# Staging of attention output rows for the pooling phase, and the load order on the sync queue around the hand-over

A Trainium2 kernel in raw Bass, reviewed for correctness before it was run.

## The reference

~~~python
import math
import jax, jax.numpy as jnp
from jax import lax
import numpy as np
D_MODEL = 1024
BATCH = 1
SEQ = 2048
DEPTH = 2
N_MIXERS = 2
N_GLA = (DEPTH + 1) // 2
N_POOL = DEPTH // 2
GLA_HEADS = 4
GLA_KD = D_MODEL // 2
GLA_VD = D_MODEL
GLA_DK = GLA_KD // GLA_HEADS
GLA_DV = GLA_VD // GLA_HEADS
GLA_GATE_RANK = 16
GLA_GATE_NORMALIZER = 16.0
GLA_CHUNK = 64
GLA_IN = 2 * GLA_KD + 2 * GLA_VD + GLA_GATE_RANK
POOL_EXPAND = 2
POOL_WIDTH = POOL_EXPAND * D_MODEL
POOL_WINDOWS = (2, 4, 8, 16)
POOL_GROUPS = len(POOL_WINDOWS)
POOL_GW = POOL_WIDTH // POOL_GROUPS
DEEPNORM_ALPHA = (2.0 * DEPTH) ** 0.25
DEEPNORM_BETA = (8.0 * DEPTH) ** -0.25
LN_EPS = 1e-5
RMS_EPS = 1e-6
kernel_name = "gla_pool_interleaved_deepnorm"
def _layernorm(x, g, b):
    xf = x.astype(jnp.float32)
    mu = jnp.mean(xf, axis=-1, keepdims=True)
    var = jnp.mean(jnp.square(xf - mu), axis=-1, keepdims=True)
    y = (xf - mu) * lax.rsqrt(var + LN_EPS) * g.astype(jnp.float32) + b.astype(jnp.float32)
    return y.astype(x.dtype)
def _gla_mixer(x, w_in, w_gk, b_gk, norm_w, w_out):
    B, T, _ = x.shape
    nc = T // GLA_CHUNK
    h = (x @ w_in).astype(jnp.float32)
    q, k, v, g, lr = jnp.split(
        h, [GLA_KD, 2 * GLA_KD, 2 * GLA_KD + GLA_VD, 2 * GLA_KD + 2 * GLA_VD], axis=-1)
    gk = jax.nn.log_sigmoid(lr @ w_gk.astype(jnp.float32) + b_gk.astype(jnp.float32))
    gk = gk / GLA_GATE_NORMALIZER
    def heads(t, dh):
        return t.reshape(B, nc, GLA_CHUNK, GLA_HEADS, dh).transpose(0, 3, 1, 2, 4)
    q = heads(q, GLA_DK) * (GLA_DK ** -0.5)
    k = heads(k, GLA_DK)
    v = heads(v, GLA_DV)
    gk = heads(gk, GLA_DK)
    bcum = jnp.cumsum(gk, axis=-2)
    b_last = bcum[..., -1:, :]
    qe = q * jnp.exp(bcum)
    ke = k * jnp.exp(-bcum)
    kd = k * jnp.exp(b_last - bcum)
    mask = jnp.tril(jnp.ones((GLA_CHUNK, GLA_CHUNK), dtype=bool))
    scores = jnp.einsum('bhncd,bhnsd->bhncs', qe, ke)
    scores = jnp.where(mask, scores, 0.0)
    o_intra = jnp.einsum('bhncs,bhnsv->bhncv', scores, v)
    kv = jnp.einsum('bhncd,bhncv->bhndv', kd, v)
    decay = jnp.exp(b_last[..., 0, :])
    def step(S, inp):
        dec, kvc = inp
        return dec[..., None] * S + kvc, S
    S0 = jnp.zeros((B, GLA_HEADS, GLA_DK, GLA_DV), jnp.float32)
    _, S_prev = lax.scan(step, S0, (jnp.moveaxis(decay, 2, 0), jnp.moveaxis(kv, 2, 0)))
    S_prev = jnp.moveaxis(S_prev, 0, 2)
    o = o_intra + jnp.einsum('bhncd,bhndv->bhncv', qe, S_prev)
    o = o.transpose(0, 2, 3, 1, 4).reshape(B, T, GLA_HEADS, GLA_DV)
    o = o * lax.rsqrt(jnp.mean(jnp.square(o), axis=-1, keepdims=True) + RMS_EPS)
    o = o * norm_w.astype(jnp.float32)
    o = o.reshape(B, T, GLA_VD) * jax.nn.silu(g)
    return o.astype(x.dtype) @ w_out
def _pool_mixer(x, w_in, w_grp, b_grp, scale, w_out):
    B, T, _ = x.shape
    h = x @ w_in
    u, z = jnp.split(h, [POOL_WIDTH], axis=-1)
    u = u.astype(jnp.float32).reshape(B, T, POOL_GROUPS, POOL_GW)
    cs = jnp.cumsum(u, axis=1)
    pos = jnp.arange(1, T + 1, dtype=jnp.float32)
    pooled = []
    for gi, w in enumerate(POOL_WINDOWS):
        cs_g = cs[:, :, gi]
        lag = jnp.pad(cs_g, ((0, 0), (w, 0), (0, 0)))[:, :T]
        cnt = jnp.minimum(pos, float(w))[None, :, None]
        pooled.append((cs_g - lag) / cnt)
    p = jnp.stack(pooled, axis=2) - u
    m = jnp.einsum('btgc,gcd->btgd', p, w_grp.astype(jnp.float32)) + b_grp.astype(jnp.float32)
    m = m.reshape(B, T, POOL_WIDTH) * scale.astype(jnp.float32)
    y = m * jax.nn.silu(z.astype(jnp.float32))
    return y.astype(x.dtype) @ w_out
def setup_inputs(seed: int = 0) -> dict:
    key = jax.random.key(seed)
    ks = jax.random.split(key, 16)
    f32 = jnp.float32
    nrm = lambda k, s, sc: (jax.random.normal(k, s, f32) * sc)
    return {
        "x": jax.random.normal(ks[0], (BATCH, SEQ, D_MODEL), f32),
        "gla_w_in": nrm(ks[1], (N_GLA, D_MODEL, GLA_IN), D_MODEL ** -0.5),
        "gla_w_gk": nrm(ks[2], (N_GLA, GLA_GATE_RANK, GLA_KD), GLA_GATE_RANK ** -0.5),
        "gla_b_gk": nrm(ks[3], (N_GLA, GLA_KD), 0.02),
        "gla_norm_w": 1.0 + nrm(ks[4], (N_GLA, GLA_DV), 0.02),
        "gla_w_out": nrm(ks[5], (N_GLA, GLA_VD, D_MODEL), GLA_VD ** -0.5 * DEEPNORM_BETA),
        "pool_w_in": nrm(ks[6], (N_POOL, D_MODEL, 2 * POOL_WIDTH), D_MODEL ** -0.5),
        "pool_w_grp": nrm(ks[7], (N_POOL, POOL_GROUPS, POOL_GW, POOL_GW), POOL_GW ** -0.5),
        "pool_b_grp": nrm(ks[8], (N_POOL, POOL_GROUPS, POOL_GW), 0.02),
        "pool_scale": 1.0 + nrm(ks[9], (N_POOL, POOL_WIDTH), 0.02),
        "pool_w_out": nrm(ks[10], (N_POOL, POOL_WIDTH, D_MODEL), POOL_WIDTH ** -0.5 * DEEPNORM_BETA),
        "ln_g": 1.0 + nrm(ks[11], (DEPTH, D_MODEL), 0.02),
        "ln_b": nrm(ks[12], (DEPTH, D_MODEL), 0.02),
    }
def reference(x, gla_w_in, gla_w_gk, gla_b_gk, gla_norm_w, gla_w_out,
              pool_w_in, pool_w_grp, pool_b_grp, pool_scale, pool_w_out, ln_g, ln_b):
    for i in range(DEPTH):
        j = i // N_MIXERS
        if i % N_MIXERS == 0:
            y = _gla_mixer(x, gla_w_in[j], gla_w_gk[j], gla_b_gk[j], gla_norm_w[j], gla_w_out[j])
        else:
            y = _pool_mixer(x, pool_w_in[j], pool_w_grp[j], pool_b_grp[j], pool_scale[j], pool_w_out[j])
        x = _layernorm(DEEPNORM_ALPHA * x + y, ln_g[i], ln_b[i])
    return x
_drawn_inputs = setup_inputs
def setup_inputs(seed=0):
    import zlib
    import numpy as np
    out = dict(_drawn_inputs(seed))
    spreads = {}
    factors = {'gla_b_gk': 8.0, 'gla_norm_w': 8.0, 'pool_b_grp': 8.0, 'pool_scale': 8.0}
    for name, (base, spread) in spreads.items():
        noise = np.random.default_rng([zlib.crc32(name.encode()), seed]).standard_normal(out[name].shape)
        drawn = base * np.exp(spread * noise) if base else spread * noise
        out[name] = __import__('jax').numpy.asarray(drawn.astype(out[name].dtype))
    for name, factor in factors.items():
        out[name] = (out[name] * factor).astype(out[name].dtype)
    return out
~~~

## The kernel before

This version passed the check below.

Parts that the change does not touch are left out, as marked.

~~~python
import concourse.bass as bass
from concourse import mybir
from contextlib import ExitStack
F32 = mybir.dt.float32
F32R = mybir.dt.float32r
I32 = mybir.dt.int32
ALU = mybir.AluOpType
ACT = mybir.ActivationFunctionType
ds = bass.ds
P = 128
SEQ = 2048
D = 1024
KT = D // P
HEADS = 4
DK = 128
DV = 256
CHUNK = 64
GATE_RANK = 16
GATE_NORMALIZER = 16.0
NT = SEQ // P
BLK = 512
NB = SEQ // BLK
KD = HEADS * DK
VD = HEADS * DV
POOL_W = 2048
WINDOWS = (2, 4, 8, 16)
GROUPS = len(WINDOWS)
GW = POOL_W // GROUPS
GT = GW // P
MT = POOL_W // P
PAD = max(WINDOWS)
ALPHA = 4.0 ** 0.25
LN_EPS = 1e-5
RMS_EPS = 1e-6
SBUF_START, SBUF_END = 16512, 229344
PRODUCTS = 7
HALF_K = KT // 2
ORDER = (1, 5, 6, 2, 7, 3, 4)
DMA = 16
class Program:
    ROWS = 2
    QKV_LOADS = 5
    def __init__(self, nc, ctx, a):
        self.nc, self.at, self.a = nc, SBUF_START, a
        sems = lambda name, n: [ctx.enter_context(nc.semaphore(f"{name}{i}")) for i in range(n)]
        self.ps = ctx.enter_context(nc.psum_tensor("banks", [P, 8, BLK], F32))
        scratch = lambda name, shape: nc.dram_tensor(name, shape, F32).ap()
# ... lines 48 to 56 left out
        self.partial = scratch("partial", [SEQ, D])
        self.ident = self.place("ident", [P, P])
        self.correct = self.place("correct", [P, GROUPS, PAD])
        self.b_grp = self.place("b_grp", [P, MT])
        self.scale = self.place("scale", [P, MT])
        self.score_carrier = self.place("score_carrier", [P, 1])
        self.stats_carrier = self.place("stats_carrier", [P, 1])
        self.eps_rms = self.place("eps_rms", [P, 1])
        self.eps_ln = self.place("eps_ln", [P, 1])
        self.mix_at = self.at
        self.mean_w = self.place("mean_w", [P, P], F32R)
        self.mask = self.place("mask", [P, HEADS, P])
        self.keep = self.place("keep", [P, BLK])
        self.decay = self.place("decay", [P, HEADS, SEQ // CHUNK])
        self.b_gk = self.place("b_gk", [P, HEADS])
        self.norm_w = self.place("norm_w", [P, DV // P])
        self.ln_at = self.at
        self.ln_g, self.ln_b = self.place("a_ln_g", [P, D]), self.place("a_ln_b", [P, D])
        self.out_hi_at, self.at = self.at, self.at + KT * D * 4
        self.out_lo_at = self.at
        self.out_raw = self.place("a_w_raw", [P, KT, D])
        self.out_loaded, self.ln_loaded = sems("out_loaded", KT // 2), sems("ln_loaded", 1)[0]
        self.at = self.ln_at
        self.b_hi, self.b_lo, self.b_raw = {}, {}, {}
        for j in ORDER:
# ... lines 82 to 136 left out
    def load_qkv(self, sp, t, s):
        sp.dma_start(self.q[s][:, :, 0:P], self.q_tiles[ds(t, 1), :, :].rearrange("o p (h c) -> (o p) h c", c=P)
                     ).then_inc(self.qkv_loaded[s], DMA)
        for dst, src in ((self.k, self.k_tiles), (self.k2, self.k2_tiles), (self.kn, self.kn_tiles),
                         (self.v, self.v_tiles)):
            sp.dma_start(dst[s][:], src[ds(t, 1), :, :].rearrange("o p c -> (o p) c")).then_inc(self.qkv_loaded[s], DMA)
    def load_pair(self, sp, raw, m, s):
        z_src = self.a["pool_w_in"][0].rearrange("(k p) c -> p k c", p=P)
        sp.dma_start(raw[:, 0:KT, :], self.w_fused[m]).then_inc(self.pair_loaded[s], DMA)
        sp.dma_start(raw[:, KT:2 * KT, :], z_src[:, :, m * P + POOL_W:(m + 1) * P + POOL_W]
                     ).then_inc(self.pair_loaded[s], DMA)
    def load_out_rows(self, sp, n):
        src = self.a["gla_w_out"][0].rearrange("(k p) c -> p k c", p=P)
        sp.dma_start(self.out_raw[:, 2 * n:2 * n + 2, :], src[:, 2 * n:2 * n + 2, :]).then_inc(self.out_loaded[n], DMA)
# ... lines 151 to 157 left out
def prepare(nc, p, a):
    IN, ROWS = 4, 2
    V_LOADS = {1: (0, 0), 7: (0, BLK), 3: (HALF_K, BLK), 2: (HALF_K, 0)}
    V_LOADS_AT = {6: 1, 8: 7, 11: 3, 14: 2}
    V_PARTS = {1: 4, 7: 8, 5: 12, 3: 12, 6: 16, 2: 16, 4: 16}
    FIRST_PART = 18
    PAIR_AT = 23
    OUT_LAG = 2
# ... lines 166 to 177 left out
    with ExitStack():
        held = []
        def sem(name):
            held.append(nc.alloc_semaphore("p_" + name))
# ... lines 182 to 197 left out
        TILES = GROUPS * KT
        SPLIT_AT = 2
# ... lines 200 to 215 left out
        with nc.Block() as block:
            @block.sync
            def _(sp):
                def load_in(n):
                    if n >= IN:
                        sp.wait_ge(turned, n - IN + 1)
                    sp.dma_start(w_in[n % IN][:], src_in[n % KT, :, n // KT * GW:(n // KT + 1) * GW]
                                 ).then_inc(in_loaded[n % IN], DMA)
                def load_x(t):
                    if t >= ROWS:
                        sp.wait_ge(x_turned, t - ROWS + 1)
                    first = p.x_tile(t) * P
                    sp.dma_start(rows[t % ROWS][:], a["x"][0][first:first + P, :]).then_inc(rows_loaded[t % ROWS], DMA)
                def store_x(t):
                    sp.wait_ge(x_copied, t + 1)
# ... lines 231 to 242 left out
                def load_grp(g):
                    for c in range(GT):
                        if g:
                            sp.wait_ge(g_lo, (g - 1) * GT + c + 1)
                        sp.dma_start(w_grp[:, c, :], src_grp[:, g, c, :]).then_inc(grp_loaded[c], DMA)
                def store(n):
# ... lines 249 to 275 left out
            def _(pool):
# ... lines 277 to 303 left out
                a11, a12, a21, a22 = (r[:, q * HALF_K:(q + 1) * HALF_K, :] for q in range(4))
                pool.wait_ge(g_lo, GROUPS * GT)
                pool.wait_ge(p.in_loaded[0], 2 * DMA)
                nc.gpsimd.tensor_tensor(s1[:], a21, a22, ALU.add).then_inc(w_summed, 1)
# ... lines 308 to 313 left out
            def _(pe):
# ... lines 315 to 332 left out
                for n in range(TILES):
# ... lines 334 to 341 left out
                    for c in range(GT):
                        if n % KT == 0:
                            pe.wait_ge(g_lo, g * GT + c + 1)
                        last = split_product(nc, out_ps[n % 2], t_hi[n % 2][:, c, :], t_lo[n % 2][:, c, :],
                                             grp_hi[g % 2][:, c, :], grp_lo[g % 2][:, c, :], c == 0, c == GT - 1)
                    last.then_inc(multiplied, 1)
            @block.scalar
            def _(act):
# ... lines 350 to 359 left out
                for n in range(TILES):
# ... lines 361 to 378 left out
                    if n >= FIRST_PART:
                        j, rows = part(n)
                        act.wait_ge(b_summed, V_PARTS[j])
                        nc.scalar.activation(p.b_hi[j][:, rows, :], p.b_raw[j][:, rows, :], ACT.Copy).then_inc(b_hi_done, 1)
                for n in range(TILES - OUT_LAG, TILES):
                    copy_out(n)
            @block.vector
            def _(dve):
                def grp_part(g, c):
                    dve.wait_ge(g_hi, g * GT + c + 1)
                    nc.vector.tensor_tensor(grp_lo[g % 2][:, c, :], w_grp[:, c, :], grp_hi[g % 2][:, c, :].bitcast(F32),
                                            ALU.subtract).then_inc(g_lo, 1)
# ... lines 391 to 406 left out
        for s in held:
            nc.gpsimd.sem_clear(s)
            nc.release_semaphore(s)
def project(nc, p, a):
    V_STEPS = NT // 2
    EPOCH = V_STEPS
    STEPS = 3 * EPOCH
    UNITS = (("g", 0), ("g", 1), ("qk", 0), ("qk", 1), ("g", 2), ("qk", 2), ("qk", 3), ("g", 3))
    STEP_OF = {unit: r for r, unit in enumerate(UNITS)}
    HALF = SEQ // 2
    HALF_CHUNKS = HALF // CHUNK
    POS = {j: n for n, j in enumerate(ORDER)}
    PAIR_ROWS = 2 * GATE_RANK
    RANK_ROWS = 3 * PAIR_ROWS
    GATE_AT = {0: (1, 1), 1: (3, 3), 2: (5, 0), 3: (6, 4)}
    ABS_AT = {0: (1, 1), 1: (3, 3), 2: (5, 0), 3: (6, 4)}
    LN_AT = {0: (1, 2), 1: (3, 4), 2: (5, 1), 3: (6, 5)}
    SUB_AT = {0: (1, 3), 1: (3, 5), 2: (5, 2), 3: (7, -1)}
    SCAN_AT = {0: (1, 5), 1: (4, -1), 2: (5, 4), 3: (7, 0)}
    EXPS_AT = {0: (2, 0), 1: (4, 0), 2: (5, 5), 3: (7, 1)}
    ENDS_AT = {0: (2, 1), 1: (4, 1), 2: (6, -1), 3: (7, 2)}
    ENDS_EXP_AT = {0: (2, 2), 1: (4, 2), 2: (6, 0), 3: (7, 2)}
    Q_AT = {0: (3, -1), 1: (4, 2), 2: (6, -1), 3: (7, 2)}
    KEYS_AT = {0: ((3, -1), (2, 5)), 1: ((4, 3), (4, 4)), 2: ((6, 1), (6, 0)), 3: ((7, 3), (7, 5))}
    TURN_KEYS_AT = {0: (3, 2), 1: (4, 6), 2: (6, 3), 3: (8, 2), 7: (7, 6)}
    COPY_KEYS_AT = {0: (3, 2), 1: (5, -1), 2: (6, 3), 3: (8, 2), 7: (8, -1)}
    GK_PART_AT = {0: (0, 3), 1: (2, 3), 2: (4, 3), 3: (5, 3)}
    SILU_AT = {0: (1, 4), 1: (2, 4), 2: (5, 2), 3: (8, 5)}
    NORM_AT = {0: (2, -1), 1: (3, 1), 2: (6, 2), 3: (9, -1)}
    LATE_P5 = (STEP_OF["qk", 1], STEP_OF["qk", 3])
    LAST = 2 * HEADS - 1
    NATIVE = (5, 6)
    TURN_HI = {0: (0, 3), 1: (0, 4), 2: (0, 5), 3: (1, -1), 4: (1, 0), 5: (1, 3), 6: (1, 5)}
    TURN_LO = {0: (0, 4), 1: (0, 5), 2: (1, -1), 3: (1, 0), 4: (1, 1), 5: (1, 5), 6: (2, 1)}
# ... lines 441 to 479 left out
    def sem(name):
        held.append(nc.alloc_semaphore("h_" + name))
# ... lines 482 to 499 left out
    MAIN, ALT = 0, 1
# ... lines 501 to 544 left out
    CHAINED = 3
    def keys_due(i, n):
        return [(m, o) for o in range(2) for m in due({h: at[o] for h, at in KEYS_AT.items()}, i, n)]
    with nc.Block() as block:
        @block.sync
        def _(sp):
            def load_pair(i):
                if i < V_STEPS:
                    p.load_x_pair(sp, raws[i % 2], i)
                    return
                for b in range(2):
                    sp.dma_start(raws[i % 2][:, b * KT:(b + 1) * KT, :], w_src[:, :, column(i, b):column(i, b) + P]
                                 ).then_inc(pair_loaded[i % 2], DMA)
            def load_x(e, n):
                sp.wait_ge(product_mm, 7 * (e * EPOCH - 1) + n + 1)
                sp.dma_start(x_raw[ORDER[n]][:], p.x_in[e - 1, (0, 1, 3, 7, 4, 5, 6)[ORDER[n] - 1]]
# ... lines 561 to 568 left out
            def load_rows(u):
                if u > KT:
                    sp.wait_ge(x_turned, u - KT)
                first = p.x_tile(u) * P
                sp.dma_start(rows[:], a["x"][0][first:first + P, :]).then_inc(rows_loaded, DMA)
            def store_x(u):
                sp.wait_ge(x_copied, u - KT + 1)
# ... lines 576 to 1183 left out
    for s in held:
        nc.gpsimd.sem_clear(s)
        nc.release_semaphore(s)
def attend_and_norm(nc, p, a, phase):
# ... lines 1188 to 1215 left out
    res = p.place("a_res", [P, D])
    stats = p.place("a_stats", [P, 2, 6])
    moments = p.place("a_moments", [P, 2])
    rstd = p.place("a_rstd", [P, 1])
    shift = p.place("a_shift", [P, 1])
    tile_decay = p.place("a_tile_decay", [P, HEADS, NT])
    out = [p.place(f"a_out{s}", [P, D]) for s in range(2)]
    p.out_end = p.at
    p.at = p.mix_raw_at
    v_hi0, v_lo0, v_hi1, v_lo1 = (p.place(f"a_v_{n}", [P, VD], F32R) for n in ("hi0", "lo0", "hi1", "lo1"))
    v_hi, v_lo = [v_hi0, v_hi1], [v_lo0, v_lo1]
    p.at = p.out_end
    stage_rows = p.place("a_stage_rows", [P, 2, 2 * P])
    assert p.at <= p.mix_raw_at
    stage_a, stage_b, stage_t = p.stage_a, p.stage_b, p.stage_t
    sem = lambda name: phase.enter_context(nc.semaphore("a_" + name))
    st_rows, st_turned, st_copied, st_sum, st_stored = (
        sem(n) for n in ("st_rows", "st_turned", "st_copied", "st_sum", "st_stored"))
    summed_squares = sem("summed_squares")
    g_loaded, x_loaded = ([sem(f"{n}{s}") for s in range(2)] for n in ("g_loaded", "x_loaded"))
    out_stored = p.x1_stored
    (w_hi_done, w_lo_done, zeroed, scored, masked, kv_mm, states, o_mm, squared, summed, rms_mid, rms_done, o_read,
     gated_done, o_hi_done, o_lo_done, y_mm, y_read, stats_done, moments_done, rstd_done, shifted, normed,
     out_done, kv_hi_done, kv_lo_done, sum_hi_done, sum_lo_done) = (
        sem(n) for n in (
            "w_hi_done", "w_lo_done", "zeroed", "scored", "masked", "kv_mm", "states", "o_mm", "squared", "summed",
            "rms_mid", "rms_done", "o_read", "gated_done", "o_hi_done", "o_lo_done", "y_mm", "y_read", "stats_done",
            "moments_done", "rstd_done", "shifted", "normed", "out_done", "kv_hi_done",
            "kv_lo_done", "sum_hi_done", "sum_lo_done"))
    score_ps = p.ps[:, 0, :]
    o_ps = p.ps[:, 1:3, :].rearrange("p b c -> p (b c)")
    kv_ps = p.ps[:, 3:5, :].rearrange("p b c -> p (b c)")
    sum_ps = p.ps[:, 5, :]
    y_ps = [p.ps[:, 6 + half, :] for half in range(2)]
    LAG, TAIL = 2, 3
    STAGED = NT // 2
    CHUNKS = NT // 2
    def run(engine, step, end):
        for t in range(TAIL + 1):
            step(t, t % 2, min(t, TAIL), t // 2)
        with engine.Fori((TAIL + 1) // 2, STAGED // 2) as pair:
            for s in range(2):
                step(pair * 2 + s, s, TAIL, pair)
        for t in range(STAGED, end):
            step(t, t % 2, TAIL, t // 2, t - STAGED)
    def has(t, lag, behind):
        return lag >= behind and not (isinstance(t, int) and t - behind >= NT)
    def has_next(t):
        return not (isinstance(t, int) and t + 1 >= NT)
    def staged(c):
        return c is not None and c < CHUNKS
    def staged_before(c):
        return c is not None and 1 <= c <= CHUNKS
    def sync(sp, load_first):
        def load_g(t, s):
            sp.dma_start(g[s][:], p.g_tiles[ds(t, 1), :, :].rearrange("o p c -> (o p) c")).then_inc(g_loaded[s], DMA)
        def load_x(t, s):
            sp.dma_start(x[s][:], a["x"][0][ds(t * P, P), :]).then_inc(x_loaded[s], DMA)
        def load_stage_rows(c, pair, kk, r):
            if r:
                sp.wait_ge(st_turned, c * 2 + 1)
            else:
                if c:
                    sp.wait_ge(st_turned, c * 2)
                sp.wait_ge(out_stored[kk], (pair - 1) * DMA)
                sp.wait_ge(out_stored[1 - kk], (pair + (kk - 2)) * DMA)
            rows = p.x1[ds((pair + 4 * r - STAGED // 2) * P, P), :].rearrange("p (h c) -> p h c", h=2)
            sp.dma_start(stage_rows[:], rows[:, :, kk * 2 * P:(kk + 1) * 2 * P]).then_inc(st_rows, DMA)
        def store_stage(c, pair, kk):
            sp.wait_ge(st_sum, c * 4)
            cols = ds((pair + (-STAGED // 2 if kk else -STAGED // 2 - 1)) * P, P)
            k = (1 - kk) * 2
            for j, src in ((1, stage_a[:, 0, :, :]), (2, stage_a[:, 1, :, :]), (3, stage_b[:, 1, :, :]),
                           (5, stage_t[:, 0, :, :]), (6, stage_t[:, 1, :, :]), (7, stage_t[:, 2, :, :]),
                           (4, stage_t[:, 3, :, :])):
                sp.dma_start(p.x_terms[0, j - 1, :, k:k + 2, cols], src).then_inc(st_stored, DMA)
        for i in range(4):
            first, col = (2 + i % 2) * HALF_K, (HEADS - 1) * 2 + i // 2
            sp.dma_start(p.g_tiles[first:first + HALF_K, :, col * P:(col + 1) * P].rearrange("t p c -> p t c"),
                         p.g_main[:, i, :].rearrange("p (t c) -> p t c", c=P)).then_inc(p.g_stored[0], DMA)
        for n in (2, 3):
            p.load_out_rows(sp, n)
        for s, n in enumerate((6 * 4, 2 * 4)):
            sp.wait_ge(p.g_stored[s], n * DMA)
        for stored, n in ((p.q_stored, 2), (p.k_stored, 4), (p.kn_stored, 2)):
            sp.wait_ge(stored, 2 * HEADS * n * DMA)
        p.load_qkv(sp, 1, 1)
        for s in range(2):
            load_g(s, s)
        load_x(0, 0)
        p.load_norm(sp)
        load_x(1, 1)
        def step(t, s, lag, pair, c=None):
            static = isinstance(t, int)
            if staged(c):
                load_stage_rows(c, pair, s, 0)
            if lag >= 1 and not (static and t + 1 >= NT):
                sp.wait_ge(gated_done, t)
                load_g(t + 1, 1 - s)
            if has(t, lag, TAIL):
                sp.wait_ge(out_done, (t - TAIL) * 2 + 2)
                sp.dma_start(p.x1[ds((t - TAIL) * P, P), :], out[1 - s][:]).then_inc(out_stored[1 - s], DMA)
            if staged_before(c):
                store_stage(c, pair, s)
            if not (static and t + 2 >= NT):
                sp.wait_ge(o_mm, t + 1)
                p.load_qkv(sp, t + 2, s)
            if staged(c):
                load_stage_rows(c, pair, s, 1)
            if lag >= LAG and not (static and t >= NT):
                sp.wait_ge(y_read, (t - LAG) * 2 + 2)
                load_x(t, s)
            if static and t == NT:
                sp.wait_ge(o_mm, NT)
                sp.wait_ge(kv_mm, NT - 1)
                sp.wait_ge(gated_done, NT)
                sp.wait_ge(st_stored, CHUNKS * PRODUCTS * DMA)
                load_first(sp)
        def store_last():
            sp.wait_ge(out_done, NT * 2)
            sp.dma_start(p.x1[(NT - 1) * P:NT * P, :], out[1][:]).then_inc(out_stored[1], DMA)
        def y_ended():
            sp.wait_ge(y_mm, NT * 2)
        run(sp, step, NT + 2)
        return y_ended, store_last
    def tensor(pe):
        def mean(t, c):
            pe.wait_ge(sum_lo_done, t)
            pe.wait_ge(rms_mid, t - 1)
            if staged_before(c):
                pe.wait_ge(st_copied, c * 2)
            nc.tensor.matmul(sum_ps, p.mean_w[:], sum_hi[:], start=True, stop=False)
            nc.tensor.matmul(sum_ps, p.mean_w[:], sum_lo[:], start=False, stop=True).then_inc(summed, 1)
        def y_half(t, s, half, lag, c):
            u = t - LAG
# ... lines 1351 to 1356 left out
                    mean(t, c)
                last = split_product(nc, y_ps[half], o_hi[s][:, kt, :], o_lo[s][:, kt, :],
                                     w_hi[:, kt, half * BLK:(half + 1) * BLK],
                                     w_lo[:, kt, half * BLK:(half + 1) * BLK], kt == 0, kt == KT - 1)
            last.then_inc(y_mm, 1)
        def turn_stage(t, c, r):
            pe.wait_ge(st_rows, (c * 2 + (r + 1)) * DMA)
            if r:
                pe.wait_ge(st_copied, c * 2 + 1)
            else:
                pe.wait_ge(rms_mid, t)
            for b in range(4):
                last = nc.tensor.transpose(sum_ps[:, b * P:(b + 1) * P], stage_rows[:, b // 2, b % 2 * P:(b % 2 + 1) * P],
                                           p.ident[:])
            last.then_inc(st_turned, 1)
        def scores_of(s):
            for h in range(HEADS):
                head = slice(h * P, (h + 1) * P)
                nc.tensor.matmul(score_ps[:, h * P:h * P + CHUNK], k[s][:, head], q[s][:, h, 0:CHUNK],
                                 start=True, stop=True)
                last = nc.tensor.matmul(score_ps[:, h * P + CHUNK:(h + 1) * P], k2[s][:, head],
                                        q[s][:, h, CHUNK:P], start=True, stop=True)
            last.then_inc(scored, 1)
        def kv(s):
            for h in range(HEADS):
                keys, values = slice(h * DK, (h + 1) * DK), slice(h * DV, (h + 1) * DV)
                last = split_product(nc, kv_ps[:, values], kn_hi[s][:, keys], kn_lo[s][:, keys],
                                     v_hi[s][:, values], v_lo[s][:, values], True, True)
            last.then_inc(kv_mm, 1)
        def outputs(s):
            for b in range(2):
                for j in range(4 * b, 4 * b + 4):
                    h = j // 2
                    nc.tensor.matmul(o_ps[:, j * P:(j + 1) * P], v[s][:, j * P:(j + 1) * P],
                                     scores[s][:, h * P:(h + 1) * P], start=j == 4 * b, stop=False,
                                     skip_group_check=True)
                for j in range(4 * b, 4 * b + 4):
                    queries = q[s][:, j // 2, :].rearrange("p (a c) -> p a c", c=CHUNK)[:, 0::2, :]
                    last = nc.tensor.matmul(o_ps[:, j * P:(j + 1) * P].rearrange("p (a c) -> p a c", c=CHUNK),
                                            state[s][:, j * P:(j + 1) * P], queries, start=False, stop=True,
                                            skip_group_check=True)
            last.then_inc(o_mm, 1)
        def step(t, s, lag, pair, c=None):
            attends = has(t, lag, 0)
            if attends:
                pe.wait_ge(in_loaded[s], (pair + 1) * (p.QKV_LOADS * DMA))
                pe.wait_ge(masked, t)
                scores_of(s)
# ... lines 1405 to 1424 left out
        def banks_read():
# ... lines 1426 to 1428 left out
            pe.wait_ge(rms_mid, NT)
            pe.wait_ge(st_copied, CHUNKS * 2)
        def y_banks_read():
            pe.wait_ge(y_read, NT * 2)
        return banks_read, y_banks_read
    def scalar(act):
        def kv_parts(t, s, pair, lag):
            act.wait_ge(in_loaded[s], (pair + 1) * (p.QKV_LOADS * DMA))
            if lag >= 2:
                act.wait_ge(kv_mm, t - 1)
            nc.scalar.activation(kn_hi[s][:], kn[s][:], ACT.Copy).then_inc(kv_hi_done, 1)
            nc.scalar.activation(v_hi[s][:], v[s][:], ACT.Copy).then_inc(kv_hi_done, 1)
        def w_parts(t, first, end):
            if isinstance(t, int) and t < LAG:
                for kt in range(t * KT // LAG + first, t * KT // LAG + end):
                    act.wait_ge(p.out_loaded[kt // 2], DMA)
                    nc.scalar.activation(w_hi[:, kt, :], raw[:, kt, :], ACT.Copy).then_inc(w_hi_done, 1)
        def norm_scale(t, s, pair):
            u = t - TAIL
            act.wait_ge(shifted, u + 1)
            act.wait_ge(out_stored[1 - s], (pair + s - 2) * DMA)
            nc.scalar.activation(out[1 - s][:], res[:], ACT.Identity, scale=rstd[:, 0:1], bias=shift[:, 0:1]
                                 ).then_inc(normed, 1)
        def rstd_of(t):
# ... lines 1453 to 1457 left out
            nc.scalar.activation(rstd[:], rstd[:], ACT.Exp, scale=-0.5).then_inc(rstd_done, 1)
        def copy_stage(c, r):
            act.wait_ge(st_turned, c * 2 + (r + 1))
            if c:
                act.wait_ge(st_sum, c * 4)
                act.wait_ge(st_stored, c * (PRODUCTS * DMA))
            stage = stage_b if r else stage_a
            nc.scalar.activation(stage[:].rearrange("p h k t -> p (h k t)"), sum_ps, ACT.Copy).then_inc(st_copied, 1)
        kv_parts(0, 0, 0, 0)
        nc.scalar.preload_act_table_set("natural_log_exp_and_others")
        def step(t, s, lag, pair, c=None):
            if has(t, lag, 1):
                act.wait_ge(summed_squares, t)
                nc.scalar.activation(sum_hi[:], square_sum[:], ACT.Copy).then_inc(sum_hi_done, 1)
            if has(t, lag, TAIL):
                norm_scale(t, s, pair)
            if staged_before(c):
                copy_stage(c - 1, 1)
            if has(t, lag, 1):
                u = t - 1
                act.wait_ge(summed, t)
                act.wait_ge(o_read, u)
                nc.scalar.activation(rms[:].rearrange("p h c -> p (h c)"), sum_ps, ACT.Ln,
                                     bias=p.eps_rms[:]).then_inc(rms_mid, 1)
                act.wait_ge(rms_mid, t)
                nc.scalar.activation(rms[:], rms[:], ACT.Exp, scale=-0.5).then_inc(rms_done, 1)
                act.wait_ge(gated_done, t)
                if lag >= TAIL:
                    act.wait_ge(y_mm, t * 2 - 4)
                nc.scalar.activation(o_hi[1 - s][:].rearrange("p k c -> p (k c)"), gated[:], ACT.Copy
                                     ).then_inc(o_hi_done, 1)
            w_parts(t, 0, 2)
            if has_next(t):
                kv_parts(t + 1, 1 - s, pair + s, lag + 1)
            if has(t, lag, 0):
                act.wait_ge(o_mm, t + 1)
                nc.scalar.activation(square[:], o_ps, ACT.Square).then_inc(squared, 1)
            w_parts(t, 2, 4)
            if staged(c):
                copy_stage(c, 0)
            if has(t, lag, LAG) and not (isinstance(t, int) and t > NT):
                rstd_of(t)
# ... lines 1500 to 1509 left out
    def gpsimd(pool):
        t1, t2, t3, t4 = (stage_t[:, n, :, :] for n in range(4))
        b11, b21, b12, b22 = stage_a[:, 0, :, :], stage_a[:, 1, :, :], stage_b[:, 0, :, :], stage_b[:, 1, :, :]
        for c in range(CHUNKS):
            pool.wait_ge(st_copied, 2 * c + 2)
            if c:
                pool.wait_ge(st_stored, c * PRODUCTS * DMA)
            nc.gpsimd.tensor_tensor(t1, b12, b11, ALU.subtract).then_inc(st_sum, 1)
            nc.gpsimd.tensor_tensor(t3, b22, b12, ALU.subtract).then_inc(st_sum, 1)
# ... lines 1519 to 1522 left out
    def vector(dve):
        def advance(t, s):
            dve.wait_ge(kv_mm, t + 1)
            dve.wait_ge(states, t)
            dve.wait_ge(o_mm, t)
            for h in range(HEADS):
                cols = slice(h * DV, (h + 1) * DV)
# ... lines 1530 to 1532 left out
            last.then_inc(states, 1)
        def gate(t, s, pair):
            by_head = lambda ap: ap.rearrange("p (h j c) -> p h j c", j=2, c=P)
            dve.wait_ge(rms_done, t)
# ... lines 1537 to 1540 left out
            dve.wait_ge(o_read, t)
            dve.wait_ge(g_loaded[1 - s], (pair + s) * DMA)
            nc.vector.tensor_tensor(gated[:], gated[:], g[1 - s][:], ALU.mult).then_inc(gated_done, 1)
        def norm_end(t, s, pair):
            u = t - TAIL
            dve.wait_ge(normed, u + 1)
            nc.vector.tensor_tensor(out[1 - s][:], out[1 - s][:], ln_g[:], ALU.mult).then_inc(out_done, 1)
            dve.wait_ge(out_done, u * 2 + 1)
            nc.vector.tensor_tensor(out[1 - s][:], out[1 - s][:], ln_b[:], ALU.add).then_inc(out_done, 1)
        def residual(t, s, pair):
            u = t - LAG
            dve.wait_ge(ln_loaded, 2 * DMA)
            dve.wait_ge(x_loaded[s], pair * DMA)
            dve.wait_ge(normed, u)
            for half in range(2):
# ... lines 1556 to 1591 left out
        dve.wait_ge(zeroed, 1)
        def step(t, s, lag, pair, c=None):
            if has(t, lag, 1):
                dve.wait_ge(squared, t)
# ... lines 1596 to 1615 left out
            if has(t, lag, 1):
                dve.wait_ge(o_hi_done, t)
                dve.wait_ge(gated_done, t)
                nc.vector.tensor_tensor(o_lo[1 - s][:].rearrange("p k c -> p (k c)"), gated[:],
                                        o_hi[1 - s][:].rearrange("p k c -> p (k c)").bitcast(F32), ALU.subtract
# ... lines 1621 to 1635 left out
def pool_mix_and_out(nc, p, a, out_dram, phase):
    HALF = SEQ // 2
    HT = HALF // P // 2
    MIX, OUT = 2 * MT, NT
    STEPS = MIX + OUT
    SECOND = MIX + OUT // 2
    LAST_OF_EPOCH = (-1, MT - 1, MIX - 1, SECOND - 1)
    POS = {j: n for n, j in enumerate(ORDER)}
    NATIVE = (4, 5)
    TURNS = tuple(n for n in range(PRODUCTS) if n not in NATIVE) + NATIVE
    HI_TURNED, LO_TURNED = ({0: (0, 0), 1: (0, 1), 2: (0, 4), 3: (1, -1), 6: (1, 3), 4: (1, 4), 5: (1, 5)},
                            {0: (0, 0), 1: (0, 1), 2: (0, 4), 3: (1, -1), 6: (1, 3), 4: (1, 4), 5: (2, -1)})
    PRELOADED = 2
    TERMS = (5, 6, 7, 4)
    CHUNKS, FIRST_CHUNK = 2 * HT, 2
    OUT_CHUNKS, FIRST_OUT_CHUNK = 2 * HALF_K, MT + 2
    TILES = tuple(range(GT, MT)) + (1, 2, 3, 0) + (0,) + tuple(range(KT, KT + GT)) + tuple(range(GT, KT)) + tuple(range(KT + GT, MT)) + (1, 2, 3)
# ... lines 1653 to 1709 left out
    sem = lambda name: phase.enter_context(nc.semaphore("m_" + name))
# ... lines 1711 to 1726 left out
    SETS = set_of(STEPS - 1) + 1
# ... lines 1728 to 1746 left out
    def group(i):
        return TILES[i] // GT
    def links(i):
        return group(i) + 2 + (1 if i < MT else 0)
# ... lines 1751 to 1768 left out
        return w_summed, 4 * s + {5: 1, 6: 2, 7: 3, 3: 4}[j]
    def bank(i, j):
        return p.ps[:, i % 2 * 3 + {1: 0, 2: 0, 6: 1, 7: 1, 4: 1, 5: 2, 3: 2}[j], :]
    def pair_cols(n):
        return slice(n * P, (n + 1) * P)
    def added(i, n):
        return out_added, 6 * (i - MIX) + n
    def stores_to(i):
        return sum((1 if n < SECOND else 2) * DMA for n in range(MIX, i + 1) if n % 3 == i % 3)
    N1, N2 = slice(0, BLK), slice(BLK, HALF)
    body = slice(PAD, PAD + HALF)
    def load_first(sp):
        p.load_pair(sp, p.pair_raw0, TILES[0], 0)
        for n, dst in enumerate((ahead[0], ahead[1], first_raw)):
            sp.dma_start(dst[:], p.x_terms[0, ORDER[n] - 1]).then_inc(x_loaded[n], DMA)
    def sync(sp, y_ended, store_last):
        out_src = a["pool_w_out"][0].rearrange("(k p) c -> p k c", p=P)
        def load_pair(s):
            i = first_step(s)
            if i < MIX:
                p.load_pair(sp, raw[s % 2], TILES[i], s % 2)
                return
            first, cols = (KT, 0)[epoch(i) - 2], (i - MIX) % KT * 2 * P
            v = raw[s % 2][:].rearrange("p (k b) t -> p k (b t)", b=2)
            for half in range(2):
                k = half * HALF_K
                sp.dma_start(v[:, k:k + HALF_K, :],
                             p.mixed[first + k:first + k + HALF_K, :, cols:cols + 2 * P].rearrange("k p c -> p k c")
                             ).then_inc(pair_loaded[s % 2], DMA)
        def load_x(e, n):
            j = ORDER[n]
            dst = ahead[n] if n < PRELOADED else x_raw[j]
# ... lines 1801 to 1808 left out
            sp.dma_start(dst[:], src).then_inc(x_loaded[n], DMA)
        def load_stage_rows(t):
            if t:
                sp.wait_ge(stage_turned, 2 * t)
# ... lines 1813 to 1817 left out
            for s in range(2):
                sp.dma_start(rows[s][:], p.x1[HALF + (t + s * HT) * P:HALF + (t + s * HT + 1) * P, :]
                             ).then_inc(rows_loaded[s], DMA)
        def store_stage(c):
            t, kk = c // 2, c % 2
            sp.wait_ge(stage_sum, 4 * (c + 1))
            for j, src in ((1, stage_a[:, 0, :, :]), (2, stage_a[:, 1, :, :]), (3, stage_b[:, 1, :, :]),
                           (5, stage_t[:, 0, :, :]), (6, stage_t[:, 1, :, :]), (7, stage_t[:, 2, :, :]),
                           (4, stage_t[:, 3, :, :])):
                sp.dma_start(p.x_terms[1, j - 1, :, 2 * kk:2 * kk + 2, pair_cols(t)], src).then_inc(stage_stored, DMA)
        def load_out_rows(c):
            if c:
                sp.wait_ge(out_summed, 4 * c)
# ... lines 1831 to 1841 left out
        def store_mixed(i):
            sp.wait_ge(mixed, i + 1)
            src = (win_a, win_b)[group(i) % 2]
            half = i // MT
            sp.dma_start(p.mixed[TILES[i], :, half * HALF:(half + 1) * HALF], src[:, body]).then_inc(stored, DMA)
        def rows_of(dram, i):
            t = (i - MIX) % KT * 2 * P
            return dram[t:t + 2 * P, :].rearrange("(b p) c -> p b c", p=P)
        def load_res(i):
# ... lines 1851 to 1858 left out
            else:
                sp.wait_ge(out_stored[s], stores_to(i - 3))
            if i >= SECOND:
                of = i - KT
                sp.wait_ge(out_stored[of % 3], stores_to(of))
            sp.dma_start(res[s][:], rows_of(p.x1 if i < SECOND else p.partial, i)).then_inc(res_loaded[s], DMA)
        def store_partial(i):
            sp.wait_ge(*added(i, 6))
            sp.dma_start(rows_of(p.partial, i), res[i % 3][:]).then_inc(out_stored[i % 3], DMA)
        def store_out(i, b):
            sp.wait_ge(normed, 2 * (i - SECOND) + b + 1)
            t = (i - SECOND) * 2 * P + b * P
            sp.dma_start(out_dram[t:t + P, :], res[i % 3][:, b, :]).then_inc(out_stored[i % 3], DMA)
        y_ended()
        load_x(0, 3)
        load_pair(1)
        load_x(0, 4)
        load_x(0, 6)
        store_last()
        load_x(0, 5)
        for i in range(STEPS):
            s, o, c = set_of(i), i - 1, i - FIRST_CHUNK
            if i == MIX:
                load_res(MIX)
            if i and follows(o):
                sp.wait_ge(product_mm, 7 * o + PRODUCTS)
                load_x(epoch(i), PRODUCTS - 1)
            if i != MT and s + 2 < SETS:
                for n in (0, 3, 6):
# ... lines 1888 to 1891 left out
                elif first_step(s + 2) >= MIX:
                    sp.wait_ge(stored, min(i - 1, MIX) * DMA)
                load_pair(s + 2)
            if 0 <= c < CHUNKS and c % 2 == 0:
                load_stage_rows(c // 2)
            if 1 <= c <= CHUNKS:
                store_stage(c - 1)
            if c == CHUNKS + 1:
                sp.wait_ge(stage_stored, CHUNKS * PRODUCTS * DMA)
                for n in range(PRELOADED):
                    load_x(1, n)
            if 0 <= i - FIRST_OUT_CHUNK - 2 < OUT_CHUNKS:
                store_out_terms(i - FIRST_OUT_CHUNK - 2)
            if i == FIRST_OUT_CHUNK + OUT_CHUNKS + 2:
                sp.wait_ge(out_terms_stored, OUT_CHUNKS * DMA)
            if i in (FIRST_OUT_CHUNK + OUT_CHUNKS + 2, MIX + 2):
                e = epoch(i) + 1
                for n in range(PRELOADED):
                    sp.wait_ge(x_lo_done, turns_to(e - 1, n))
                    load_x(e, n)
            if i == SECOND:
                for n in range(PRELOADED):
# ... lines 1914 to 1940 left out
        for i in range(STEPS - 3, STEPS):
            sp.wait_ge(out_stored[i % 3], stores_to(i))
    def tensor(pe, banks_read, y_banks_read):
        def turn_stage(c):
            t, kk = c // 2, c % 2
# ... lines 1946 to 2003 left out
    def scalar(act, y_ended, last_rstd, last_scale, scaled):
# ... lines 2005 to 2014 left out
        def turn_hi(e, n):
# ... lines 2016 to 2019 left out
            nc.scalar.activation(x_hi[j][:], loaded(e, n), ACT.Copy).then_inc(x_hi_done, 1)
        def copy_stage(c):
            act.wait_ge(stage_turned, c + 1)
            if c:
# ... lines 2024 to 2394 left out
_INS = ["x", "gla_w_in", "gla_w_gk", "gla_b_gk", "gla_norm_w", "gla_w_out", "pool_w_in", "pool_w_grp",
        "pool_b_grp", "pool_scale", "pool_w_out", "ln_g", "ln_b"]
def kernel(**inputs):
# ... lines 2398 to 2402 left out
    for name in _INS:
        arrays[f"in_{name}"] = np.ascontiguousarray(inputs[name])
        a[name] = nc.dram_tensor(f"in_{name}", arrays[f"in_{name}"].shape, F32, kind="ExternalInput").ap()
    out = nc.dram_tensor("out", (1, SEQ, D), F32, kind="ExternalOutput").ap()
# ... lines 2407 to 2410 left out
~~~

## The change

The change shortens the path by which finished `x1` rows are loaded, transposed and turned into the pool phase's first product terms during the second half of attention. It gives the staged rows two buffers, the second in the space of the no longer needed `keep`, so that both row tiles of a chunk can be fetched ahead of the transposes. The ScalarE copy of the second transposed tile moves ahead of the norm scaling. The sync queue is also reordered so that the first pool weight pair is fetched as soon as attention's matmuls release its space, and less urgent output-weight rows go later.

~~~diff
--- before.py
+++ after.py
@@ -65,8 +65,9 @@
         self.eps_ln = self.place("eps_ln", [P, 1])
         self.mix_at = self.at
         self.mean_w = self.place("mean_w", [P, P], F32R)
         self.mask = self.place("mask", [P, HEADS, P])
+        self.keep_at = self.at
         self.keep = self.place("keep", [P, BLK])
         self.decay = self.place("decay", [P, HEADS, SEQ // CHUNK])
         self.b_gk = self.place("b_gk", [P, HEADS])
         self.norm_w = self.place("norm_w", [P, DV // P])
@@ -1224,10 +1225,12 @@
     p.at = p.mix_raw_at
     v_hi0, v_lo0, v_hi1, v_lo1 = (p.place(f"a_v_{n}", [P, VD], F32R) for n in ("hi0", "lo0", "hi1", "lo1"))
     v_hi, v_lo = [v_hi0, v_hi1], [v_lo0, v_lo1]
     p.at = p.out_end
-    stage_rows = p.place("a_stage_rows", [P, 2, 2 * P])
+    stage_rows = [p.place("a_stage_rows0", [P, 2, 2 * P])]
     assert p.at <= p.mix_raw_at
+    p.at = p.keep_at
+    stage_rows.append(p.place("a_stage_rows1", [P, 2, 2 * P]))
     stage_a, stage_b, stage_t = p.stage_a, p.stage_b, p.stage_t
     sem = lambda name: phase.enter_context(nc.semaphore("a_" + name))
     st_rows, st_turned, st_copied, st_sum, st_stored = (
         sem(n) for n in ("st_rows", "st_turned", "st_copied", "st_sum", "st_stored"))
@@ -1271,17 +1274,14 @@
             sp.dma_start(g[s][:], p.g_tiles[ds(t, 1), :, :].rearrange("o p c -> (o p) c")).then_inc(g_loaded[s], DMA)
         def load_x(t, s):
             sp.dma_start(x[s][:], a["x"][0][ds(t * P, P), :]).then_inc(x_loaded[s], DMA)
         def load_stage_rows(c, pair, kk, r):
-            if r:
-                sp.wait_ge(st_turned, c * 2 + 1)
-            else:
-                if c:
-                    sp.wait_ge(st_turned, c * 2)
-                sp.wait_ge(out_stored[kk], (pair - 1) * DMA)
-                sp.wait_ge(out_stored[1 - kk], (pair + (kk - 2)) * DMA)
+            if c:
+                sp.wait_ge(st_turned, c * 2 - 1 + r)
+            sp.wait_ge(out_stored[kk], (pair - 1) * DMA)
+            sp.wait_ge(out_stored[1 - kk], (pair + (kk - 2)) * DMA)
             rows = p.x1[ds((pair + 4 * r - STAGED // 2) * P, P), :].rearrange("p (h c) -> p h c", h=2)
-            sp.dma_start(stage_rows[:], rows[:, :, kk * 2 * P:(kk + 1) * 2 * P]).then_inc(st_rows, DMA)
+            sp.dma_start(stage_rows[r][:], rows[:, :, kk * 2 * P:(kk + 1) * 2 * P]).then_inc(st_rows, DMA)
         def store_stage(c, pair, kk):
             sp.wait_ge(st_sum, c * 4)
             cols = ds((pair + (-STAGED // 2 if kk else -STAGED // 2 - 1)) * P, P)
             k = (1 - kk) * 2
@@ -1292,46 +1292,47 @@
         for i in range(4):
             first, col = (2 + i % 2) * HALF_K, (HEADS - 1) * 2 + i // 2
             sp.dma_start(p.g_tiles[first:first + HALF_K, :, col * P:(col + 1) * P].rearrange("t p c -> p t c"),
                          p.g_main[:, i, :].rearrange("p (t c) -> p t c", c=P)).then_inc(p.g_stored[0], DMA)
-        for n in (2, 3):
-            p.load_out_rows(sp, n)
         for s, n in enumerate((6 * 4, 2 * 4)):
             sp.wait_ge(p.g_stored[s], n * DMA)
         for stored, n in ((p.q_stored, 2), (p.k_stored, 4), (p.kn_stored, 2)):
             sp.wait_ge(stored, 2 * HEADS * n * DMA)
         p.load_qkv(sp, 1, 1)
-        for s in range(2):
-            load_g(s, s)
+        load_g(0, 0)
+        for n in (2, 3):
+            p.load_out_rows(sp, n)
+        load_g(1, 1)
         load_x(0, 0)
         p.load_norm(sp)
         load_x(1, 1)
         def step(t, s, lag, pair, c=None):
             static = isinstance(t, int)
             if staged(c):
-                load_stage_rows(c, pair, s, 0)
+                for r in range(2):
+                    load_stage_rows(c, pair, s, r)
+            if static and t == NT:
+                sp.wait_ge(o_mm, NT)
+                sp.wait_ge(kv_mm, NT - 1)
+                p.load_pair(sp, p.pair_raw0, GT, 0)
+                store_stage(c, pair, s)
+                sp.wait_ge(gated_done, NT)
+                sp.wait_ge(st_stored, CHUNKS * PRODUCTS * DMA)
+                load_first(sp)
             if lag >= 1 and not (static and t + 1 >= NT):
                 sp.wait_ge(gated_done, t)
                 load_g(t + 1, 1 - s)
             if has(t, lag, TAIL):
                 sp.wait_ge(out_done, (t - TAIL) * 2 + 2)
                 sp.dma_start(p.x1[ds((t - TAIL) * P, P), :], out[1 - s][:]).then_inc(out_stored[1 - s], DMA)
-            if staged_before(c):
+            if staged_before(c) and t < NT:
                 store_stage(c, pair, s)
             if not (static and t + 2 >= NT):
                 sp.wait_ge(o_mm, t + 1)
                 p.load_qkv(sp, t + 2, s)
-            if staged(c):
-                load_stage_rows(c, pair, s, 1)
             if lag >= LAG and not (static and t >= NT):
                 sp.wait_ge(y_read, (t - LAG) * 2 + 2)
                 load_x(t, s)
-            if static and t == NT:
-                sp.wait_ge(o_mm, NT)
-                sp.wait_ge(kv_mm, NT - 1)
-                sp.wait_ge(gated_done, NT)
-                sp.wait_ge(st_stored, CHUNKS * PRODUCTS * DMA)
-                load_first(sp)
         def store_last():
             sp.wait_ge(out_done, NT * 2)
             sp.dma_start(p.x1[(NT - 1) * P:NT * P, :], out[1][:]).then_inc(out_stored[1], DMA)
         def y_ended():
@@ -1365,9 +1366,9 @@
                 pe.wait_ge(st_copied, c * 2 + 1)
             else:
                 pe.wait_ge(rms_mid, t)
             for b in range(4):
-                last = nc.tensor.transpose(sum_ps[:, b * P:(b + 1) * P], stage_rows[:, b // 2, b % 2 * P:(b % 2 + 1) * P],
+                last = nc.tensor.transpose(sum_ps[:, b * P:(b + 1) * P], stage_rows[r][:, b // 2, b % 2 * P:(b % 2 + 1) * P],
                                            p.ident[:])
             last.then_inc(st_turned, 1)
         def scores_of(s):
             for h in range(HEADS):
@@ -1468,12 +1469,12 @@
         def step(t, s, lag, pair, c=None):
             if has(t, lag, 1):
                 act.wait_ge(summed_squares, t)
                 nc.scalar.activation(sum_hi[:], square_sum[:], ACT.Copy).then_inc(sum_hi_done, 1)
+            if staged_before(c):
+                copy_stage(c - 1, 1)
             if has(t, lag, TAIL):
                 norm_scale(t, s, pair)
-            if staged_before(c):
-                copy_stage(c - 1, 1)
             if has(t, lag, 1):
                 u = t - 1
                 act.wait_ge(summed, t)
                 act.wait_ge(o_read, u)
@@ -1777,9 +1778,8 @@
         return sum((1 if n < SECOND else 2) * DMA for n in range(MIX, i + 1) if n % 3 == i % 3)
     N1, N2 = slice(0, BLK), slice(BLK, HALF)
     body = slice(PAD, PAD + HALF)
     def load_first(sp):
-        p.load_pair(sp, p.pair_raw0, TILES[0], 0)
         for n, dst in enumerate((ahead[0], ahead[1], first_raw)):
             sp.dma_start(dst[:], p.x_terms[0, ORDER[n] - 1]).then_inc(x_loaded[n], DMA)
     def sync(sp, y_ended, store_last):
         out_src = a["pool_w_out"][0].rearrange("(k p) c -> p k c", p=P)
@@ -1870,10 +1870,10 @@
             t = (i - SECOND) * 2 * P + b * P
             sp.dma_start(out_dram[t:t + P, :], res[i % 3][:, b, :]).then_inc(out_stored[i % 3], DMA)
         y_ended()
         load_x(0, 3)
+        load_x(0, 4)
         load_pair(1)
-        load_x(0, 4)
         load_x(0, 6)
         store_last()
         load_x(0, 5)
         for i in range(STEPS):
~~~

## The check

The check is the build for the chip, then a run in the instruction-level simulator with its race detector on. The run must end, and the outputs must be finite and agree with the reference within bounds. The ways it can end:

A. it passes
B. a data race: two accesses to the same memory (SBUF, PSUM or DRAM) that nothing orders, a PSUM bank conflict among them
C. a semaphore race: a wait that different increments can meet, or an increment or clear that is not ordered with a wait and can change what the wait sees
D. deadlock or hang: instructions wait on each other for ever, whether the build finds the cycle, the simulator stops, or the run times out
E. NaN or inf turns up in an output or on the way
F. wrong values: finite, but they differ from the reference by more than the check allows
G. a read of memory that was never written or still holds another tile's data, or an access out of bounds
H. the build refuses the kernel: no space, an operand or instruction that the hardware rules do not allow, or a check of the builder such as low-precision accumulation
I. the chip stops the program with an error

## The review, before the run

**Second staging buffer.** `stage_rows[1]` is `[P, 2, 2 * P]`, 2048 bytes per partition, exactly the size of `keep` (`[P, BLK]`). Neither `decay` nor `norm_w` is overrun. `keep` appears to belong to the projection block, which has ended. The assert against `mix_raw_at` still covers buffer 0. `p.at` is left at a different address, which matters only if the pool phase does not set it; that code is hidden.

**Buffer reuse.** Buffer 0 for chunk c was last read by transpose number 2(c-1)+1 = 2c-1, and buffer 1 by number 2c. `sp.wait_ge(st_turned, c * 2 - 1 + r)` gives exactly these values. Safe.

**Source rows in `x1`.** At t=8 (pair 4, kk 0) the loads read tiles 0 and 4. The waits need three stores on `out_stored[0]` (tiles 0, 2, 4) and two on `out_stored[1]` (tiles 1, 3). These are all the stores issued so far. At t=9 both need three, again exact. Safe.

**Arrival of the rows: the least trusted place.** Both loads still end in `.then_inc(st_rows, DMA)` on one semaphore. Before, the r=1 load waited for `st_turned >= c * 2 + 1`. The r=0 data had then been consumed, so only one load was in flight.

Now `for r in range(2): load_stage_rows(c, pair, s, r)` issues both back to back. For c=0 nothing separates them. For later c the r=1 load waits only for the previous chunk's transpose and for `out_stored` values already met.

PE still waits with `pe.wait_ge(st_rows, (c * 2 + (r + 1)) * DMA)`. For c=0, r=0 that is 16. Two outstanding DMAs will each add 16, so the r=1 load, or a mixture of both, can supply the 16. PE may then transpose `stage_rows[0]` before it has landed. The r=1 wait, 32, is sound.

The Trainium skill's page "DMA: Bandwidth & Descriptors" says completion is not FIFO per issuing engine, and asks for one semaphore per in-flight slot. The shared queue is therefore no defence. Other two-slot loads follow that rule: `g_loaded[s]`, `x_loaded[s]`, `rows_loaded[s]`. This one kept a single semaphore after gaining a second slot.

**Early pair load.** `TILES[0]` is `GT`, so the tile is unchanged. `v_hi0` and `v_lo0` (4 KiB each) start at `mix_raw_at`, and the pair is 16·128·4 = 8 KiB. If `pair_raw0` lies there, its last reader is the kv product of tile 14, which `kv_mm >= NT - 1` covers. The placement is hidden, so some doubt remains.

**Sync order at t=16.** `store_stage(8)` waits for `st_sum >= 32`, which needs `st_copied` 16 from ScalarE's step 16. The store of tile 13 now follows `gated_done >= 16` and the full `st_stored`. Tile 13's scaling needs only tile 11 stored, and tile 15's scaling at step 18 is the first to need tile 13. No cycle. `staged_before(c) and t < NT` is evaluated only when c is an integer, so the `Fori` body is unaffected.

**ScalarE order.** `copy_stage(c - 1, 1)` needs the transpose that precedes `mean(t, c)`. From the visible code that transpose does not need the current step's `norm_scale`. Its `st_stored` wait was already passed by `copy_stage(c - 1, 0)`. No deadlock seen.

**Other moves.** `load_out_rows` for rows 4 to 7 still precedes their use at t=1 and signals per-load semaphores. Swapping `load_x(0, 4)` with `load_pair(1)` keeps separate semaphores. Shapes, dtypes and arithmetic are unchanged.

The expected first failure is the ambiguous `st_rows` wait at c=0. It could instead be reported as an unordered DMA write and PE read of `stage_rows[0]`.

Chances: A 12%, B 10%, C 69%, D 3%, E 1%, F 2%, G 1%, H 2%, I 0%.
Forecast: C

## The result

The version failed with a semaphore race.

~~~text
SemaphoreRace: PE (I-8780) waits for semaphore $208 a_st_rows >= 16, which can be met by SP (I-7360) (incremented it to 16) and also by SP (I-7363) (incremented it to 32): on hardware the wait may pass after either.
~~~

## The repair

A later version passed the same check. Against the failing version:

~~~diff
--- before.py
+++ after.py
@@ -1226,20 +1226,20 @@
     v_hi0, v_lo0, v_hi1, v_lo1 = (p.place(f"a_v_{n}", [P, VD], F32R) for n in ("hi0", "lo0", "hi1", "lo1"))
     v_hi, v_lo = [v_hi0, v_hi1], [v_lo0, v_lo1]
     p.at = p.out_end
     stage_rows = [p.place("a_stage_rows0", [P, 2, 2 * P])]
     assert p.at <= p.mix_raw_at
     p.at = p.keep_at
     stage_rows.append(p.place("a_stage_rows1", [P, 2, 2 * P]))
     stage_a, stage_b, stage_t = p.stage_a, p.stage_b, p.stage_t
     sem = lambda name: phase.enter_context(nc.semaphore("a_" + name))
-    st_rows, st_turned, st_copied, st_sum, st_stored = (
-        sem(n) for n in ("st_rows", "st_turned", "st_copied", "st_sum", "st_stored"))
+    st_turned, st_copied, st_sum, st_stored = (sem(n) for n in ("st_turned", "st_copied", "st_sum", "st_stored"))
+    st_rows = [sem(f"st_rows{r}") for r in range(2)]
     summed_squares = sem("summed_squares")
     g_loaded, x_loaded = ([sem(f"{n}{s}") for s in range(2)] for n in ("g_loaded", "x_loaded"))
     out_stored = p.x1_stored
     (w_hi_done, w_lo_done, zeroed, scored, masked, kv_mm, states, o_mm, squared, summed, rms_mid, rms_done, o_read,
      gated_done, o_hi_done, o_lo_done, y_mm, y_read, stats_done, moments_done, rstd_done, shifted, normed,
      out_done, kv_hi_done, kv_lo_done, sum_hi_done, sum_lo_done) = (
         sem(n) for n in (
             "w_hi_done", "w_lo_done", "zeroed", "scored", "masked", "kv_mm", "states", "o_mm", "squared", "summed",
             "rms_mid", "rms_done", "o_read", "gated_done", "o_hi_done", "o_lo_done", "y_mm", "y_read", "stats_done",
@@ -1274,19 +1274,19 @@
             sp.dma_start(g[s][:], p.g_tiles[ds(t, 1), :, :].rearrange("o p c -> (o p) c")).then_inc(g_loaded[s], DMA)
         def load_x(t, s):
             sp.dma_start(x[s][:], a["x"][0][ds(t * P, P), :]).then_inc(x_loaded[s], DMA)
         def load_stage_rows(c, pair, kk, r):
             if c:
                 sp.wait_ge(st_turned, c * 2 - 1 + r)
             sp.wait_ge(out_stored[kk], (pair - 1) * DMA)
             sp.wait_ge(out_stored[1 - kk], (pair + (kk - 2)) * DMA)
             rows = p.x1[ds((pair + 4 * r - STAGED // 2) * P, P), :].rearrange("p (h c) -> p h c", h=2)
-            sp.dma_start(stage_rows[r][:], rows[:, :, kk * 2 * P:(kk + 1) * 2 * P]).then_inc(st_rows, DMA)
+            sp.dma_start(stage_rows[r][:], rows[:, :, kk * 2 * P:(kk + 1) * 2 * P]).then_inc(st_rows[r], DMA)
         def store_stage(c, pair, kk):
             sp.wait_ge(st_sum, c * 4)
             cols = ds((pair + (-STAGED // 2 if kk else -STAGED // 2 - 1)) * P, P)
             k = (1 - kk) * 2
             for j, src in ((1, stage_a[:, 0, :, :]), (2, stage_a[:, 1, :, :]), (3, stage_b[:, 1, :, :]),
                            (5, stage_t[:, 0, :, :]), (6, stage_t[:, 1, :, :]), (7, stage_t[:, 2, :, :]),
                            (4, stage_t[:, 3, :, :])):
                 sp.dma_start(p.x_terms[0, j - 1, :, k:k + 2, cols], src).then_inc(st_stored, DMA)
         for i in range(4):
@@ -1309,19 +1309,18 @@
             static = isinstance(t, int)
             if staged(c):
                 for r in range(2):
                     load_stage_rows(c, pair, s, r)
             if static and t == NT:
                 sp.wait_ge(o_mm, NT)
                 sp.wait_ge(kv_mm, NT - 1)
                 p.load_pair(sp, p.pair_raw0, GT, 0)
                 store_stage(c, pair, s)
-                sp.wait_ge(gated_done, NT)
                 sp.wait_ge(st_stored, CHUNKS * PRODUCTS * DMA)
                 load_first(sp)
             if lag >= 1 and not (static and t + 1 >= NT):
                 sp.wait_ge(gated_done, t)
                 load_g(t + 1, 1 - s)
             if has(t, lag, TAIL):
                 sp.wait_ge(out_done, (t - TAIL) * 2 + 2)
                 sp.dma_start(p.x1[ds((t - TAIL) * P, P), :], out[1 - s][:]).then_inc(out_stored[1 - s], DMA)
             if staged_before(c) and t < NT:
@@ -1355,19 +1354,19 @@
                 pe.wait_ge(y_read, u * 2)
             for kt in range(KT):
                 if half == 0 and kt == KT // 4 and has(t, lag, 1):
                     mean(t, c)
                 last = split_product(nc, y_ps[half], o_hi[s][:, kt, :], o_lo[s][:, kt, :],
                                      w_hi[:, kt, half * BLK:(half + 1) * BLK],
                                      w_lo[:, kt, half * BLK:(half + 1) * BLK], kt == 0, kt == KT - 1)
             last.then_inc(y_mm, 1)
         def turn_stage(t, c, r):
-            pe.wait_ge(st_rows, (c * 2 + (r + 1)) * DMA)
+            pe.wait_ge(st_rows[r], (c + 1) * DMA)
             if r:
                 pe.wait_ge(st_copied, c * 2 + 1)
             else:
                 pe.wait_ge(rms_mid, t)
             for b in range(4):
                 last = nc.tensor.transpose(sum_ps[:, b * P:(b + 1) * P], stage_rows[r][:, b // 2, b % 2 * P:(b % 2 + 1) * P],
                                            p.ident[:])
             last.then_inc(st_turned, 1)
         def scores_of(s):
~~~

## Which parts matter

Each of these was run through the same check:

- only the part of the repair at lines 1318 to 1318 (from `sp.wait_ge(gated_done, NT)`) of the failing version: failed with a semaphore race, as before
- the repair without its part at lines 1318 to 1318 (from `sp.wait_ge(gated_done, NT)`) of the failing version: passed the check

## Why

**The fault.** After the change, `load_stage_rows` is called as `for r in range(2): load_stage_rows(c, pair, s, r)`. Both DMAs end in `.then_inc(st_rows, DMA)` on one semaphore. PE takes the tiles apart by count alone: `pe.wait_ge(st_rows, (c * 2 + (r + 1)) * DMA)`.

The threshold in the message, 16, occurs only at c=0, r=0, since (0·2 + 1)·16 = 16. `run` passes `t - STAGED` as c, so this is trip t=8.

On that trip `if c:` is false, so neither load waits for `st_turned`. SP issues the r=0 load, makes two `out_stored` waits, and issues the r=1 load. The second pair of waits has the same arguments as the first, so it holds nothing back. The gap from I-7360 to I-7363 fits two waits and a DMA, though nothing printed identifies those two instructions.

Nothing on SP waits for PE between the two increments. PE's wait for 16 can therefore be met with the semaphore at 16 or at 32, as the tool says. The value 16 does not tell whether `stage_rows[0]` or `stage_rows[1]` has landed.

**Later chunks.** For c ≥ 1 the r=1 load waits for `st_turned >= 2c`, which is the second transpose of chunk c-1. That does not depend on the r=0 load of chunk c having been consumed, so the r=0 wait has the same ambiguity. The result prints one report, for chunk 0, so this is read from the code.

**Why the earlier version passed.** Its r=1 load began with `sp.wait_ge(st_turned, c * 2 + 1)`. PE had then already passed its wait and used the r=0 data. The change removed that ordering to gain overlap and kept the single counter.

**The repair.** Three places belong to the cure:
- `st_rows = [sem(f"st_rows{r}") for r in range(2)]` makes one semaphore per buffer.
- `.then_inc(st_rows[r], DMA)` signals the buffer that was loaded.
- `pe.wait_ge(st_rows[r], (c + 1) * DMA)` counts the chunks of that buffer only.

This is a cure. For c ≥ 1, load (c, r) waits for `st_turned >= c * 2 - 1 + r`. That value is reached by transpose (c-1, r), which follows PE's wait on `st_rows[r]` for chunk c-1. So at most one unconsumed load counts on each semaphore, and (c+1)·16 means that this load has landed. Both loads of a chunk may still be in flight together.

**Unrelated.** The removal of `sp.wait_ge(gated_done, NT)` plays no part. Alone, it failed with the semaphore race as before. The repair without it passed.

**Not settled.** In the failing version the r=1 wait may have been ambiguous too. For c=0 it asks for 32, and of `st_turned` load (1, 0) asks only 1, the first transpose. Whether another SP wait, such as `y_read`, orders that load later depends on PE's step order, which is left out. The separate semaphores remove the question.

## On a chip

It can do harm on a chip. The Trainium skill's "DMA: Bandwidth & Descriptors" says that the engines of one DMA finish independently, that completion is not FIFO per issuing engine, and that two in-flight DMAs on one semaphore can let a wait pass early, with stale partitions observed on trn2. Here PE could transpose partly stale `stage_rows[0]` into the pool phase's terms and give wrong values without an error; this kernel was not run on a chip.

## The review in hindsight

The forecast was right. The deciding step counted the loads in flight against PE's threshold: "Two outstanding DMAs will each add 16, so the r=1 load, or a mixture of both, can supply the 16." It also saw which ordering the change had removed, and that the neighbouring two-slot loads each have a semaphore per slot.

One statement went too far: "The r=1 wait, 32, is sound." It counted only the two loads of chunk 0. Load (1, 0) is a third increment on the same semaphore, and `sp.wait_ge(st_turned, c * 2 - 1 + r)` makes it wait for `st_turned >= 1`, the transpose before the r=1 wait. The lines printed do not order that load after the r=1 wait, so this wait should have been left open.

## What to carry to other kernels

When a single buffer becomes two so that loads can overlap, check the completion semaphore along with the buffer. If the wait that kept the second DMA behind the first one's consumer is gone, a shared count below the total of the loads issued no longer says which buffer landed. Give each in-flight slot its own semaphore, and check that the next load on it is issued only after the consumer's previous wait on it has passed and its read of the slot has finished. Issue order on one queue does not replace this.
